# A change to a kernel

A Trainium2 kernel in Tile for eight cores. Each change is traced through the code before it is run; then its result is given, and at the end why.

## The inputs

From the reference program:

~~~python
D_MODEL = 1024
BATCH = 1
SEQ = 1024
DEPTH = 1
GLA_HEADS = 4
GLA_DK = 64
GLA_DV = 128
GLA_GATE_RANK = 16
GLA_GATE_TEMP = 16.0
GLA_CHUNK = 64
SWA_HEADS = 8
SWA_KV_HEADS = 2
SWA_HEAD_DIM = 64
SWA_WINDOW = 128
SWA_BLOCK = 128
PEER_HEADS = 8
PEER_N_KEYS = 128
PEER_N_EXPERTS = PEER_N_KEYS * PEER_N_KEYS
PEER_QUERY_DIM = 256
PEER_TOPK = 16
PEER_TOKEN_BLOCK = 128
RMS_EPS = 1e-6
GLA_QK_WIDTH = GLA_HEADS * GLA_DK
GLA_WIDTH = GLA_HEADS * GLA_DV
SWA_WIDTH = SWA_HEADS * SWA_HEAD_DIM
SWA_KV_WIDTH = SWA_KV_HEADS * SWA_HEAD_DIM
MIX_WIDTH = GLA_WIDTH + SWA_WIDTH
IN_WIDTH = 2 * GLA_QK_WIDTH + GLA_WIDTH + GLA_GATE_RANK + GLA_WIDTH + SWA_WIDTH + 2 * SWA_KV_WIDTH
kernel_name = "hymba_gla_swa_peer_adaln"
_drawn_inputs = setup_float32
def setup_float32(seed: int = 0) -> dict:
    key = jax.random.key(0)
    ks = jax.random.split(key, 24)
    f32 = jnp.float32
    n = lambda k, shape, sc: (jax.random.normal(k, shape, f32) * sc)
    gain = lambda k, shape: 1.0 + 0.02 * jax.random.normal(k, shape, f32)
    half = PEER_QUERY_DIM // 2
    return {
        "x": n(ks[0], (BATCH, SEQ, D_MODEL), 1.0),
        "c": n(ks[1], (BATCH, D_MODEL), 1.0),
        "w_ada": n(ks[2], (DEPTH, D_MODEL, 6 * D_MODEL), 0.5 * D_MODEL ** -0.5),
        "b_ada": n(ks[3], (DEPTH, 6 * D_MODEL), 0.02),
        "norm1_g": gain(ks[4], (DEPTH, D_MODEL)),
        "norm2_g": gain(ks[5], (DEPTH, D_MODEL)),
        "w_in": n(ks[6], (DEPTH, D_MODEL, IN_WIDTH), D_MODEL ** -0.5),
        "w_gla_alpha": n(ks[7], (DEPTH, GLA_GATE_RANK, GLA_QK_WIDTH), GLA_GATE_RANK ** -0.5),
        "b_gla_alpha": n(ks[8], (DEPTH, GLA_QK_WIDTH), 0.1),
        "gla_norm_g": gain(ks[9], (DEPTH, GLA_WIDTH)),
        "swa_sinks": n(ks[10], (DEPTH, SWA_HEADS), 0.5),
        "swa_norm_g": gain(ks[11], (DEPTH, SWA_WIDTH)),
        "w_out": n(ks[12], (DEPTH, MIX_WIDTH, D_MODEL), MIX_WIDTH ** -0.5),
        "w_peer_q": n(ks[13], (DEPTH, D_MODEL, PEER_HEADS * PEER_QUERY_DIM), D_MODEL ** -0.5),
        "peer_keys_1": n(ks[14], (DEPTH, PEER_N_KEYS, half), half ** -0.5),
        "peer_keys_2": n(ks[15], (DEPTH, PEER_N_KEYS, half), half ** -0.5),
        "peer_u": n(ks[16], (DEPTH, PEER_N_EXPERTS, D_MODEL), D_MODEL ** -0.5),
        "peer_v": n(ks[17], (DEPTH, PEER_N_EXPERTS, D_MODEL), 0.2),
        "final_g": gain(ks[18], (D_MODEL,)),
    }
def setup_float32(seed=0):
    import zlib
    import numpy as np
    out = dict(_drawn_inputs(seed))
    spreads = {}
    factors = {'norm1_g': 7.195,
     'norm2_g': 64.0,
     'b_gla_alpha': 8.0,
     'gla_norm_g': 22.964,
     'swa_sinks': 200.0,
     'swa_norm_g': 64.0,
     'final_g': 26.028}
    for name, (base, spread) in spreads.items():
        noise = np.random.default_rng([zlib.crc32(name.encode()), seed]).standard_normal(out[name].shape)
        drawn = base * np.exp(spread * noise) if base else spread * noise
        out[name] = __import__('jax').numpy.asarray(drawn.astype(out[name].dtype))
    for name, factor in factors.items():
        out[name] = (out[name] * factor).astype(out[name].dtype)
    return out
def setup_inputs():
    return {k: jnp.asarray(v).astype(jnp.bfloat16) for k, v in setup_float32(0).items()}
~~~

## The kernel

This version passes the check below. Parts that the changes do not touch are left out, as marked.

~~~python
import numpy as np
import concourse.bass as bass
from concourse import mybir
BF = mybir.dt.bfloat16
F32 = mybir.dt.float32
I32 = mybir.dt.int32
F16 = mybir.dt.float16
F32R = mybir.dt.float32r
AF = mybir.ActivationFunctionType
OP = mybir.AluOpType
AX = mybir.AxisListType
CORES = ("core_a", "core_b", "hbm")
GROUPS = [list(range(8))]
P = 128
NEG = -3.0e38
SH = 16.0
SH2 = 64.0
def input_shard_spec():
    return {
        "w_ada": (None, None, CORES),
        "b_ada": (None, CORES),
        "peer_u": (None, CORES, None),
        "peer_v": (None, CORES, None),
    }
def _cand_pairs():
    return [(i, j) for i in range(16) for j in range(16) if (i + 1) * (j + 1) <= 16]
def kernel(tc, ins, outs):
    nc = tc.nc
    out = outs[0]
    A = {k: v for k, v in ins.items()}
# ... lines 31 to 44 left out
    NCAND = len(pairs)
# ... lines 46 to 49 left out
    with es:
# ... lines 51 to 54 left out
        def mm_tile(name="mm"):
            return ps.tile([P, 512], F32, name=name, tag="mm", bufs=2)
        def tp_tile(name="tp", dt=BF):
            return ps.tile([P, 1024], dt, name=name, tag="tp", bufs=2)
        def tu_tile(dt=BF, name="tu"):
            return ps.tile([P, 1024 if dt == BF else 512], dt, name=name, tag="tu", bufs=2)
        def acc_tile(name="acc"):
            return ps.tile([P, 512], F32, name=name, tag="acc", bufs=2)
        def xchg(dst, src, repeat=None, rearrange=None):
            with tc.collective(replica_groups=GROUPS, shared_outs=[dst], sems=1) as cc:
                (recv,) = cc.sems
                inc = cc.remote_dma_broadcast_einops(dst, src, remote_sem=recv, repeat=repeat, rearrange=rearrange)
                cc.wait_inc(recv, inc, acquire=[dst])
                return cc.last_trigger
        def after(later, earlier, sync=True):
            tc.add_manual_dep(later.ins, earlier.ins.name, mybir.DependencyInfo(
                mybir.DependencyClass.Sync if sync else mybir.DependencyClass.NoSync, mybir.DependencyReason.DATA))
        nc.scalar.preload_act_table_set("natural_log_exp_and_others")
        pid = nc.sync.partition_id()
        identf = const.tile([P, P], F32, name="identf")
        nc.scalar.dma_start(out=identf[:], in_=ident_tab[:, :])
        identb = const.tile([P, P], BF, name="identb")
        nc.vector.tensor_copy(identb[:], identf[:])
        identh = const.tile([P, P], F16, name="identh")
        nc.vector.tensor_copy(identh[:], identf[:])
        onesb = const.tile([P, P], BF, name="onesb")
        nc.vector.memset(onesb[:], 1.0)
        eps = const.tile([P, 1], F32, name="eps")
        nc.vector.memset(eps[:], 1e-6)
        cols = const.tile([P, 40], F32, name="cols")
        modc = const.tile([P, 48], F32, name="modc")
        gs1 = const.tile([P, 8], F32, name="gs1")
        gs2 = const.tile([P, 8], F32, name="gs2")
        x1T = const.tile([P, 8, P], F32, name="x1T")
        h2T = const.tile([P, 8, P], F16, name="h2T")
        gate1s = const.tile([P, 8], F32, name="gate1s")
        shift2s = const.tile([P, 8], F32, name="shift2s")
        UT = utp.tile([P, 16, 8, P], BF, name="UT", tag="ut")
        def rs_exp(dst, src, tmp, scale):
            nc.scalar.activation(tmp, src, AF.Ln, bias=eps[:, 0:1], scale=scale)
            nc.scalar.activation(dst, tmp, AF.Exp, scale=-0.5)
        iota_i = const.tile([P, P], I32, name="iota_i")
        nc.gpsimd.iota(iota_i[:], pattern=[[1, P]], base=0, channel_multiplier=0)
        iotab = const.tile([P, P], BF, name="iotab")
        nc.gpsimd.iota(iotab[:], pattern=[[1, P]], base=0, channel_multiplier=0, allow_small_or_imprecise_dtypes=True)
        rank2 = const.tile([P, 16, 16], BF, name="rank2")
        nc.gpsimd.iota(rank2[:], pattern=[[1, 16], [0, 16]], base=0, channel_multiplier=0, allow_small_or_imprecise_dtypes=True)
        codei = const.tile([P, NCAND], I32, name="codei")
        nc.gpsimd.dma_start(out=codei[:], in_=code_tab[0].partition_broadcast(P))
        fr = tc.sbuf_pool(name="front", bufs=1)
        front = fr.__enter__()
        crow = front.tile([8, P], BF, name="crow")
        nc.sync.dma_start(out=crow[:, :], in_=A["c"][0].rearrange("(r p) -> r p", p=P))
        wada = slots.tile([P, 8, 768], BF, name="wada", tag="ws")
        wsrc = A["w_ada"][0].rearrange("(k p) n -> p k n", p=P)
        nc.scalar.dma_start(out=wada[:, :, 0:384], in_=wsrc[:, :, 0:384])
        xn = front.tile([P, 2, 1024], BF, name="xn", tag="f4b")
# ... lines 112 to 115 left out
        rows = front.tile([14, P], BF, name="rows")
        rows2 = front.tile([18, P], BF, name="rows2")
        nc.scalar.dma_start(out=rows[0:6, :], in_=A["b_ada"][0].rearrange("(r p) -> r p", p=P))
        nc.scalar.dma_start(out=rows[6:14, :], in_=A["norm1_g"][0].rearrange("(r p) -> r p", p=P))
        for r0, nr, name in ((16, 2, "b_gla_alpha"), (0, 8, "norm2_g"), (8, 4, "gla_norm_g"), (12, 4, "swa_norm_g")):
            nc.gpsimd.dma_start(out=rows2[r0:r0 + nr, :], in_=A[name][0].rearrange("(r p) -> r p", p=P))
        win = slots.tile([P, 8, 2320], BF, name="win", tag="big")
        isrc = A["w_in"][0].rearrange("(k p) n -> p k n", p=P)
        nc.sync.dma_start(out=win[:, :, 2064:2192], in_=isrc[:, :, 2064:2192])
        nc.sync.dma_start(out=win[:, :, 1552:1808], in_=isrc[:, :, 1552:1808])
        dneg = front.tile([P, 256], F32, name="dneg")
        nc.sync.dma_start(out=dneg[:], in_=swa_tab[bass.ds(pid * 128, 128), :])
        pmask = front.tile([P, 8], F32, name="pmask")
        nc.sync.dma_start(out=pmask[:], in_=pm_tab[bass.ds(pid, 1), :].squeeze(0).partition_broadcast(P))
        walpha = front.tile([16, 256], BF, name="walpha")
        nc.gpsimd.dma_start(out=walpha[:], in_=A["w_gla_alpha"][0])
        causal = front.tile([P, P], F32, name="causal")
        nc.gpsimd.dma_start(out=causal[:], in_=causal_tab[:, :])
        sinkb = front.tile([P, 8], BF, name="sinkb")
        nc.gpsimd.dma_start(out=sinkb[:], in_=A["swa_sinks"][0].partition_broadcast(P))
        bias_s = front.tile([P, 8, 256], F32, name="bias_s")
        cps = tp_tile("cps")
        nc.tensor.transpose(cps[:, 0:8], crow[:, :], identb[0:8, 0:8])
        nc.vector.tensor_copy(cols[:, 0:8], cps[:, 0:8])
        ccol = cols[:, 0:8]
        sc1 = front.tile([P, 8], F32, name="sc1")
        nc.vector.tensor_scalar(sc1[:], ccol, -1.0, 80.0, OP.mult, OP.min)
        nc.scalar.activation(sc1[:], sc1[:], AF.Exp)
        nc.vector.tensor_scalar(sc1[:], sc1[:], 1.0, None, OP.add)
        nc.vector.reciprocal(sc1[:], sc1[:])
        nc.vector.tensor_mul(sc1[:], sc1[:], ccol)
        ck = front.tile([P, 8, 2], BF, name="ck")
# ... lines 148 to 150 left out
        nc.tensor.transpose(rps[:, 0:14], rows[:, :], identb[0:14, 0:14])
        nc.vector.tensor_copy(cols[:, 34:40], rps[:, 0:6])
        nc.vector.tensor_copy(cols[:, 8:16], rps[:, 6:14])
        mps = acc_tile("mps")
        for j in range(6):
# ... lines 156 to 158 left out
        modm = front.tile([P, 6], F32, name="modm")
        mv = mps[:, 0:12].rearrange("p (j t) -> p j t", t=2)
        nc.vector.tensor_tensor(modm[:], mv[:, :, 0], cols[:, 34:40], OP.add)
        nc.vector.tensor_tensor(modm[:], mv[:, :, 1], modm[:], OP.add)
        modall = front.tile([P, 8, 6], F32, name="modall")
        sent = xchg(modall[:], modm[:], repeat="R p f -> S p R f")
        for a, b in ((1808, 2064), (256, 1040), (2192, 2320), (0, 256), (1040, 1552)):
            after(nc.sync.dma_start(out=win[:, :, a:b], in_=isrc[:, :, a:b]), sent)
        wout = slots.tile([P, 8, 1024], BF, name="wout", tag="ws")
        after(nc.sync.dma_start(out=wout[:], in_=A["w_out"][0].rearrange("(k p) n -> p k n", p=P)), sent)
        kn = front.tile([P, 2, P], BF, name="kn")
        after(nc.sync.dma_start(out=kn[:, 0, :], in_=A["peer_keys_1"][0]), sent)
        after(nc.sync.dma_start(out=kn[:, 1, :], in_=A["peer_keys_2"][0]), sent)
        keysT = const.tile([P, 2, P], BF, name="keysT")
        usrc = A["peer_u"][0].rearrange("(e p) (k d) -> p e k d", p=P, k=8)
        after(nc.sync.dma_start(out=UT[:, 0:2, :, :], in_=usrc[:, 0:2, :, :]), sent)
        def turn_u(e, behind=None):
            ups = tu_tile(name="ups")
            for k in range(8):
                tr = nc.tensor.transpose(ups[:, 128 * k:128 * k + 128], UT[:, e, k, :], identb[:])
                if behind is not None and k == 0:
                    after(tr, behind, sync=False)
            for hh in range(2):
                cp = nc.scalar.copy if hh else nc.vector.tensor_copy
                cp(UT[:, e, 4 * hh:4 * hh + 4, :].rearrange("p k t -> p (k t)"), ups[:, 512 * hh:512 * hh + 512])
        sqj = front.tile([P, 2, 1024], BF, name="sqj", tag="f4a")
        rsx = front.tile([P, 2], F32, name="rsx")
        rsd = front.tile([P, 2], F32, name="rsd")
        dg = front.tile([P, 2, 2, P], BF, name="dg")
        nc.scalar.activation(sqj[:, 1, :], xn[:, 1, :], AF.Square, accum_out=rsx[:, 1:2])
        nc.vector.tensor_tensor_reduce(sqj[:, 0, :], xn[:, 0, :], xn[:, 0, :], 1.0, 0.0, OP.mult, OP.add, rsx[:, 0:1])
        rs_exp(rsd[:], rsx[:], rsx[:], 1.0 / 1024)
        for t in range(2):
# ... lines 192 to 194 left out
        for k2 in range(4):
            xp = mm_tile("xp") if k2 < 2 else tu_tile(F32, "xp")
            for k in (2 * k2, 2 * k2 + 1):
                for t in range(2):
# ... lines 199 to 204 left out
        shift2, scale2, gate2 = modc[:, 24:32], modc[:, 32:40], modc[:, 40:48]
        nc.vector.tensor_scalar(gs1[:], scale1, 1.0, 1.0 / SH, OP.add, OP.mult)
        nc.vector.tensor_tensor(gs1[:], gs1[:], cols[:, 8:16], OP.mult)
        shift1s = front.tile([P, 8], F32, name="shift1s")
        nc.vector.tensor_scalar(shift1s[:], shift1, 1.0 / SH, None, OP.mult)
        hT = front.tile([P, 8, 256], F16, name="hT")
        for k in range(8):
            if k % 2:
                hlast = nc.vector.tensor_scalar(hT[:, k, :], xr[k], gs1[:, k:k + 1], shift1s[:, k:k + 1], OP.mult, OP.add)
            else:
                nc.scalar.activation(hT[:, k, :], xr[k], AF.Identity, bias=shift1s[:, k:k + 1], scale=gs1[:, k:k + 1])
        for h in range(8):
            after(nc.vector.tensor_scalar(bias_s[:, h, :], dneg[:], float(2.0 ** -(h + 1)), None, OP.mult), hlast, sync=False)
        OWN = slice(128, 256)
        def projT(dst, lhs, tok):
            for k in range(8):
                nc.tensor.matmul(dst, lhs(k), hT[:, k, tok], start=(k == 0), stop=(k == 7))
        def proj(dst, a, b, tok):
            for k in range(8):
                nc.tensor.matmul(dst, hT[:, k, tok], win[:, k, a:b], start=(k == 0), stop=(k == 7))
        qsp = front.tile([P, 8, P], F32R, name="qsp")
        nc.gpsimd.memset(qsp[:].bitcast(F32), 0.0)
        pQ = mm_tile("pQ")
        for j in range(4):
# ... lines 229 to 232 left out
        for g in range(2):
            for u in range(2):
                nc.scalar.activation(qspv[64 * g:64 * g + 64, g, u], pqv[64 * u:64 * u + 64, 2 * g:2 * g + 2], AF.Copy, scale=0.125 * SH)
        pKs = mm_tile("pKs")
        projT(pKs[:, 0:256], lambda k: win[:, k, 2064:2192], slice(0, 256))
        ksT = front.tile([P, 256], F32R, name="ksT")
        nc.vector.tensor_scalar(ksT[:], pKs[:, 0:256], SH, None, OP.mult)
        sink = front.tile([P, 8], F32, name="sink")
        after(nc.vector.tensor_copy(sink[:], sinkb[:]), modin, sync=False)
        rps2 = tp_tile("rps2")
        after(nc.tensor.transpose(rps2[:, 0:18], rows2[:, :], identb[0:18, 0:18]), hlast, sync=False)
        nc.vector.tensor_copy(cols[:, 16:34], rps2[:, 0:18])
        nc.vector.tensor_scalar(gs2[:], scale2, 1.0, 1.0 / SH2, OP.add, OP.mult)
        nc.vector.tensor_tensor(gs2[:], gs2[:], cols[:, 16:24], OP.mult)
        nc.vector.tensor_scalar(shift2s[:], shift2, 1.0 / SH2, None, OP.mult)
        nc.vector.tensor_scalar(gate1s[:], gate1, SH, None, OP.mult)
        xT = front.tile([P, 8, P], BF, name="xT")
        xps = tp_tile("xps")
        for k in range(8):
            after(nc.tensor.transpose(xps[:, 128 * k:128 * k + 128], xn[:, 1, 128 * k:128 * k + 128], identb[:]), hlast, sync=False)
        nc.vector.tensor_copy(xT[:].rearrange("p k t -> p (k t)"), xps[:])
        pK = mm_tile("pK")
# ... lines 255 to 258 left out
        aT = front.tile([16, P], F32, name="aT")
        nc.vector.tensor_scalar(aT[:], pA[0:16, 0:128], SH, None, OP.mult)
        walf = front.tile([16, 256], F32, name="walf")
        after(nc.vector.tensor_copy(walf[:], walpha[:]), modin, sync=False)
        pZ = acc_tile("pZ")
        for p in range(2):
            nc.tensor.matmul(pZ[:, 128 * p:128 * p + 128], walf[:, 128 * p:128 * p + 128], aT[:], start=True, stop=True)
        kT = front.tile([P, 2, P], F32, name="kT")
        nc.vector.tensor_scalar(kT[:].rearrange("p a b -> p (a b)"), pK[:, 0:256], SH, None, OP.mult)
        za = front.tile([P, 2, P], F32, name="za")
        zm = front.tile([P, 2, P], F32, name="zm")
        for p in range(2):
            bcol = cols[:, 32 + p:33 + p]
            nc.scalar.activation(za[:, p, :], pZ[:, 128 * p:128 * p + 128], AF.Abs, bias=bcol)
            nc.vector.tensor_scalar(zm[:, p, :], pZ[:, 128 * p:128 * p + 128], bcol, 0.0, OP.add, OP.min)
        nc.scalar.activation(za[:], za[:], AF.Exp, scale=-1.0)
        nc.scalar.activation(za[:], za[:], AF.Ln, bias=1.0)
        nc.vector.tensor_sub(zm[:], zm[:], za[:])
        cs = front.tile([P, 2, P], F32, name="cs")
        onesf = front.tile([P, P], F32, name="onesf")
        nc.vector.memset(onesf[:], 1.0)
        for p in range(2):
            nc.vector.tensor_tensor_scan(cs[:, p, :], onesf[:], zm[:, p, :], 0.0, OP.mult, OP.add)
        scs = bias_s
        mx = front.tile([P, 8], F32, name="mx")
        for hp in range(4):
            pSc = tu_tile(F32, "pSc")
            for u in range(2):
                h = 2 * hp + u
                nc.tensor.matmul(pSc[:, 256 * u:256 * u + 256], qsp[:, h, :], ksT[:], start=True, stop=True)
            for u in range(2):
                h = 2 * hp + u
                nc.vector.tensor_tensor_reduce(scs[:, h, :], pSc[:, 256 * u:256 * u + 256], bias_s[:, h, :], 1.0, NEG,
                                               OP.add, OP.max, mx[:, h:h + 1])
        pV = mm_tile("pV")
        proj(pV[:], 512, 1024, OWN)
        pay = front.tile([P, 260], F32, name="pay")
        nc.vector.memset(pay[:, 258:260], 0.0)
        last = front.tile([P, 2], F32, name="last")
        nc.vector.tensor_scalar(last[:], cs[:, :, 127], 1.0 / 16, None, OP.mult)
        kh = front.tile([P, 2, P], F32, name="kh")
        for p in range(2):
            khx = nc.scalar.activation(kh[:, p, :], cs[:, p, :], AF.Exp, bias=last[:, p:p + 1], scale=-1.0 / 16)
        khm = nc.vector.tensor_mul(kh[:], kh[:], kT[:])
        nc.vector.tensor_copy(pay[:, 256:258], cs[:, :, 127])
        vg = front.tile([P, 512], F32R, name="vg")
        vgc = nc.scalar.mul(vg[:], pV[:], SH)
        after(vgc, khx, sync=False)
        pKh = acc_tile("pKh")
        for p in range(2):
            nc.tensor.transpose(pKh[:, 128 * p:128 * p + 128], kh[:, p, :], identf[:])
        khT = front.tile([P, 256], F32R, name="khT")
        nc.vector.tensor_copy(khT[:], pKh[:, 0:256])
        for p in range(2):
            pS = acc_tile("pS")
            nc.tensor.matmul(pS[:, 0:256], khT[:, 128 * p:128 * p + 128], vg[:, 256 * p:256 * p + 256], start=True, stop=True)
            nc.vector.tensor_copy(pay[0:64, 128 * p:128 * p + 128], pS[0:64, 0:128])
            nc.vector.tensor_copy(pay[64:128, 128 * p:128 * p + 128], pS[64:128, 128:256])
        allst = front.tile([P, 8, 260], F32, name="allst")
        sent2 = xchg(allst[:], pay[:], repeat="R p f -> S p R f")
        after(nc.sync.dma_start(out=UT[:, 2:8, :, :], in_=usrc[:, 2:8, :, :]), sent2)
        pQg = acc_tile("pQg")
        for p in range(2):
            projT(pQg[:, 128 * p:128 + 128 * p], lambda k, p=p: win[:, k, 128 * p:128 + 128 * p], OWN)
        qT = front.tile([P, 2, P], F32, name="qT")
        nc.scalar.activation(qT[:].rearrange("p a b -> p (a b)"), pQg[:, 0:256], AF.Copy, scale=0.125 * SH)
        bm = front.tile([P, 2, 8], F32, name="bm")
        nc.vector.tensor_tensor(bm[:], allst[:, :, 256:258].rearrange("p r a -> p a r"),
                                pmask[:].unsqueeze(1).to_broadcast([P, 2, 8]), OP.mult)
        pr = front.tile([P, 2, 8], F32, name="pr")
        for p in range(2):
            nc.vector.tensor_tensor_scan(pr[:, p, :], onesf[:, 0:8], bm[:, p, :], 0.0, OP.mult, OP.add)
        wst = front.tile([P, 2, 8], F32, name="wst")
        nc.vector.tensor_tensor(wst[:], pr[:, :, 7:8].to_broadcast([P, 2, 8]), pr[:], OP.subtract)
        nc.scalar.activation(wst[:], wst[:], AF.Exp, scale=1.0 / 16)
        nc.vector.tensor_tensor(wst[:], wst[:], pmask[:].unsqueeze(1).to_broadcast([P, 2, 8]), OP.mult)
        state = front.tile([P, 2, P], F32, name="state")
        str_ = front.tile([P, 2, P], F32R, name="str_")
        for p in range(2):
            nc.vector.tensor_scalar(state[:, p, :], allst[:, 0, 128 * p:128 * p + 128], wst[:, p, 0:1], None, OP.mult)
            for r in range(1, 7):
                nc.vector.scalar_tensor_tensor((state if r < 6 else str_)[:, p, :], allst[:, r, 128 * p:128 * p + 128], wst[:, p, r:r + 1],
                                               state[:, p, :], OP.mult, OP.add)
        pVs = mm_tile("pVs")
        for b in range(2):
            proj(pVs[:, 128 * b:128 * b + 128], 2192, 2320, slice(128 * b, 128 * b + 128))
        vs = front.tile([P, 256], F16, name="vs")
        after(nc.vector.tensor_copy(vs[:], pVs[:, 0:256]), khm, sync=False)
        pR = mm_tile("pR")
        proj(pR[:], 1040, 1552, OWN)
        rg = front.tile([P, 512], F32, name="rg")
        sil = front.tile([P, 512], F32, name="sil")
        nc.vector.tensor_tensor(mx[:], mx[:], sink[:], OP.max)
        nmx = front.tile([P, 8], F32, name="nmx")
        nc.vector.tensor_scalar(nmx[:], mx[:], -1.0, None, OP.mult)
        esink = front.tile([P, 8], F32, name="esink")
        nc.vector.tensor_add(esink[:], sink[:], nmx[:])
        nc.scalar.activation(esink[:], esink[:], AF.Exp)
        pexp = front.tile([P, 8, 256], F16, name="pexp", tag="f4a")
        den = front.tile([P, 8], F32, name="den")
# ... lines 359 to 362 left out
        pT = front.tile([P, 16, P], F16, name="pT", tag="f4b")
        for g in range(2):
            tps = tp_tile("tps", F16)
            for i in range(8):
                h, b = 4 * g + i // 2, i % 2
                nc.tensor.transpose(tps[:, 128 * i:128 * i + 128], pexp[:, h, 128 * b:128 * b + 128], identh[:])
            cp = nc.scalar.copy if g else nc.vector.tensor_copy
            cp(pT[:, 8 * g:8 * g + 8, :].rearrange("p a b -> p (a b)"), tps[:])
        pO = acc_tile("pO")
        for h in range(8):
# ... lines 373 to 375 left out
        osw = front.tile([P, 8, 64], F32, name="osw")
        nc.vector.scalar_tensor_tensor(osw[:], pO[:].rearrange("p (h d) -> p h d", d=64), SH,
                                       den[:].unsqueeze(2).to_broadcast([P, 8, 64]), OP.mult, OP.mult)
        junk = front.tile([P, 512], F32, name="junk")
        sss = front.tile([P, 1], F32, name="sss")
        nc.scalar.activation(junk[:], osw[:].rearrange("p a b -> p (a b)"), AF.Square, accum_out=sss[:])
        rss = front.tile([P, 1], F32, name="rss")
        rs_exp(rss[:], sss[:], sss[:], 1.0 / 512)
        mixo = front.tile([P, 1024], F16, name="mixo")
        nc.vector.tensor_scalar(mixo[:, 512:1024], osw[:].rearrange("p a b -> p (a b)"), rss[:, 0:1], 1.0 / SH, OP.mult, OP.mult)
        nc.vector.tensor_scalar(rg[:], pR[:], SH, None, OP.mult)
        nc.vector.tensor_scalar(sil[:], rg[:], -1.0, 80.0, OP.mult, OP.min)
        nc.scalar.activation(sil[:], sil[:], AF.Exp)
        nc.scalar.activation(sil[:], sil[:], AF.Ln, bias=1.0)
        nc.scalar.activation(sil[:], sil[:], AF.Exp, scale=-1.0)
        nc.vector.scalar_tensor_tensor(sil[:], sil[:], 1.0 / SH, rg[:], OP.mult, OP.mult)
        mid = cs[:].rearrange("p a (i t) -> p a i t", t=32)[:, :, :, 15]
        qi = front.tile([P, 2, 4, 32], F32, name="qi")
        nc.gpsimd.tensor_tensor(qi[:], cs[:].rearrange("p a (i t) -> p a i t", t=32),
                                mid.unsqueeze(3).to_broadcast([P, 2, 4, 32]), OP.subtract)
        nc.gpsimd.tensor_scalar(qi[:], qi[:], 960.0, None, OP.min)
        nc.scalar.activation(qi[:], qi[:], AF.Exp, scale=1.0 / 16)
        qpad = front.tile([P, 2, 2, P], F32R, name="qpad")
        qbp = front.tile([P, 2, 2, P], F32R, name="qbp")
        nc.gpsimd.memset(qpad[:].bitcast(F32), 0.0)
        nc.gpsimd.memset(qbp[:].bitcast(F32), 0.0)
        qe = front.tile([P, 2, P], F32, name="qe")
        nc.scalar.activation(qe[:], cs[:], AF.Exp, scale=1.0 / 16)
        for u in range(2):
            r = slice(64 * u, 64 * u + 64)
            nc.vector.tensor_tensor(qpad[r, :, u, :], qi[r].rearrange("p a i t -> p a (i t)"), qT[r], OP.mult)
            nc.vector.tensor_tensor(qbp[r, :, u, :], qe[r], qT[r], OP.mult)
        kd = front.tile([P, 2, 4, P], F32, name="kd")
        ki = front.tile([P, 2, 4, P], F32R, name="ki")
        kd0 = nc.vector.tensor_tensor(kd[:], mid.unsqueeze(3).to_broadcast([P, 2, 4, P]),
                                cs[:].unsqueeze(2).to_broadcast([P, 2, 4, P]), OP.subtract)
        after(kd0, khm, sync=False)
        nc.vector.tensor_scalar(kd[:], kd[:], 960.0, None, OP.min)
        nc.scalar.activation(kd[:], kd[:], AF.Exp, scale=1.0 / 16)
        nc.vector.tensor_tensor(ki[:], kd[:], kT[:].unsqueeze(2).to_broadcast([P, 2, 4, P]), OP.mult)
        pAt = mm_tile("pAt")
        for p in range(2):
# ... lines 418 to 420 left out
        at = front.tile([P, 4, P], F32R, name="at")
        nc.vector.tensor_tensor(at[:], pAt[:].rearrange("p (h t) -> p h t", t=P),
                                causal[:].unsqueeze(1).to_broadcast([P, 4, P]), OP.mult)
        oT = front.tile([P, 8, P], F16, name="oT")
        pY = [mm_tile("pY") for _ in range(2)]
        def half_out(k0, first):
            ops = tp_tile("ops", F16)
            for k in range(4):
                nc.tensor.transpose(ops[:, 128 * k:128 * k + 128], mixo[:, 128 * (k0 + k):128 * (k0 + k) + 128], identh[:])
            opv = ops[:, 0:512].rearrange("p (k t) -> p k t", t=P)
            nc.vector.tensor_tensor(oT[:, k0:k0 + 2, :], opv[:, 0:2, :], cols[:, 24 + k0:26 + k0].unsqueeze(2).to_broadcast([P, 2, P]), OP.mult)
            for k in range(2, 4):
                nc.scalar.activation(oT[:, k0 + k, :], opv[:, k, :], AF.Copy, scale=cols[:, 24 + k0 + k:25 + k0 + k])
            for j in range(8):
                for k in range(k0, k0 + 4):
                    nc.tensor.matmul(pY[j // 4][:, 128 * (j % 4):128 * (j % 4) + 128], wout[:, k, 128 * j:128 * j + 128], oT[:, k, :],
                                     start=(first and j % 4 == 0 and k == k0), stop=(not first and k == k0 + 3), skip_group_check=True)
        half_out(4, True)
        kps = tu_tile(name="kps")
        for s in range(2):
            nc.tensor.transpose(kps[:, 128 * s:128 * s + 128], kn[:, s, :], identb[:])
        nc.vector.tensor_copy(keysT[:].rearrange("p a b -> p (a b)"), kps[:, 0:256])
        pG = acc_tile("pG")
        for h in range(4):
            d = pG[:, 128 * h:128 * h + 128]
            nc.tensor.matmul(d, at[:, h, :], vg[:, 128 * h:128 * h + 128], start=True, stop=False)
            nc.tensor.matmul(d, qbp[:, h // 2, h % 2, :], str_[:, h // 2, :], start=False, stop=True)
        ssg = front.tile([P, 4], F32, name="ssg")
        rsg = front.tile([P, 4], F32, name="rsg")
        gsl = front.tile([P, 512], F32, name="gsl")
        for h in range(4):
            hs = slice(128 * h, 128 * h + 128)
            nc.scalar.activation(junk[:, hs], pG[:, hs], AF.Square, accum_out=ssg[:, h:h + 1])
        nc.vector.tensor_tensor(gsl[:], pG[:], sil[:], OP.mult)
        rs_exp(rsg[:], ssg[:], ssg[:], 1.0 / 128)
        for h in range(4):
            hs = slice(128 * h, 128 * h + 128)
            if h % 2:
                nc.vector.tensor_scalar(mixo[:, hs], gsl[:, hs], rsg[:, h:h + 1], None, OP.mult)
            else:
                nc.scalar.activation(mixo[:, hs], gsl[:, hs], AF.Copy, scale=rsg[:, h:h + 1])
        half_out(0, False)
        sq2 = front.tile([P, 8, P], BF, name="sq2")
        xg = front.tile([P, 8, P], F32, name="xg", tag="f4a")
        for j in range(8):
# ... lines 466 to 468 left out
            if j % 2:
                nc.scalar.activation(xg[:, j, :], x1T[:, j, :], AF.Copy, scale=gs2[:, j:j + 1])
            else:
                nc.gpsimd.tensor_scalar(xg[:, j, :], x1T[:, j, :], gs2[:, j:j + 1], None, OP.mult)
        ss2 = acc_tile("ss2")
        for j in range(8):
            nc.tensor.matmul(ss2[:, 0:128], onesb[:], sq2[:, j, :], start=(j == 0), stop=(j == 7))
        rs2 = front.tile([P, P], F32, name="rs2")
        rs2t = front.tile([P, P], F32, name="rs2t")
        rs_exp(rs2[:], ss2[:, 0:128], rs2t[:], 1.0 / 1024)
        ht = front.tile([P, 8, P], F32, name="ht", tag="f4b")
        for a in (0, 4):
            nc.vector.tensor_tensor(ht[:, a:a + 4, :], xg[:, a:a + 4, :], rs2[:].unsqueeze(1).to_broadcast([P, 4, P]), OP.mult)
        for j in range(4):
            nc.scalar.activation(h2T[:, j, :], ht[:, j, :], AF.Identity, bias=shift2s[:, j:j + 1])
        nc.vector.tensor_tensor(h2T[:, 4:8, :], ht[:, 4:8, :], shift2s[:, 4:8].unsqueeze(2).to_broadcast([P, 4, P]), OP.add)
        wq = slots.tile([P, 8, 2048], BF, name="wq", tag="big")
        qsrc = A["w_peer_q"][0].rearrange("(k p) n -> p k n", p=P)
        for t in range(4):
            after(nc.sync.dma_start(out=wq[:, :, 512 * t:512 * t + 512], in_=qsrc[:, :, 512 * t:512 * t + 512]), sent2)
        after(nc.sync.dma_start(out=UT[:, 8:12, :, :], in_=usrc[:, 8:12, :, :]), sent2)
        for e in range(8):
            turn_u(e)
        fr.__exit__(None, None, None)
        b2 = es.enter_context(tc.sbuf_pool(name="back", bufs=1, reuse_waits="tile"))
        h2all = b2.tile([P, 8, 8, P], F16, name="h2all")
        sent3 = xchg(h2all[:], h2T[:], repeat="R p k t -> S p R k t")
        after(nc.sync.dma_start(out=UT[:, 12:16, :, :], in_=usrc[:, 12:16, :, :]), sent3)
        qTp = b2.tile([P, 16, P], F16, name="qTp", tag="r4")
        pk = b2.tile([P, 16, P], F32, name="pk", tag="r8")
        def q_group(g):
            pq = mm_tile("pq")
            for c4 in range(4):
                c = 4 * g + c4
                for k in range(8):
                    nc.tensor.matmul(pq[:, 128 * c4:128 * c4 + 128], wq[:, k, 128 * c:128 * c + 128], h2T[:, k, :],
                                     start=(k == 0), stop=(k == 7))
            nc.scalar.copy(qTp[:, 4 * g:4 * g + 4, :].rearrange("p a b -> p (a b)"), pq[:])
        def s_group(g):
            psc = acc_tile("psc")
            for c4 in range(4):
                c = 4 * g + c4
                nc.tensor.matmul(psc[:, 128 * c4:128 * c4 + 128], qTp[:, c, :], keysT[:, c % 2, :], start=True, stop=True)
            nc.vector.scalar_tensor_tensor(pk[:, 4 * g:4 * g + 4, :].bitcast(I32),
                                           psc[:].rearrange("p (a b) -> p a b", b=P).bitcast(I32), -128,
                                           iota_i[:].unsqueeze(1).to_broadcast([P, 4, P]), OP.bitwise_and, OP.bitwise_or)
        for g in range(5):
            if g < 4:
                q_group(g)
            if g > 0:
                s_group(g - 1)
        for e in range(8, 12):
            turn_u(e)
        GA = b2.tile([P, 16, 8, P], BF, name="GA")
        gemm1 = {}
        def up(hf, e):
            pu = mm_tile("pu")
            for k in range(8):
                mmi = nc.tensor.matmul(pu[:], UT[:, e, k, :], h2all[:, :, k, 64 * hf:64 * hf + 64],
                                       start=(k == 0), stop=(k == 7))
            gl = nc.scalar.activation(GA[:, e, :, 64 * hf:64 * hf + 64], pu[:].rearrange("p (r t) -> p r t", t=64), AF.Gelu, scale=SH2)
            gemm1[hf, e] = (mmi, gl)
        for e in range(12):
            up(0, e)
            if e in (5, 7, 9, 11):
                turn_u(10 + e // 2, gemm1[0, e][0])
        v = b2.tile([P, 16, 16], F32, name="v")
        for c in range(16):
            tmpv = b2.tile([P, P], F32, name="tmpv", tag="tmpv", bufs=2)
# ... lines 538 to 540 left out
        ixi = b2.tile([P, 16, 16], I32, name="ixi")
        nc.vector.tensor_scalar(ixi[:], v[:].bitcast(I32), 127, None, OP.bitwise_and)
        vv = v[:].rearrange("p (h s) i -> p h s i", s=2)
        cand = b2.tile([P, 8, NCAND], F32, name="cand")
        pos = 0
        for i0, i1, nj in ((0, 1, 16), (1, 2, 8), (2, 3, 5), (3, 4, 4), (4, 5, 3), (5, 8, 2), (8, 16, 1)):
            ni = i1 - i0
            dst = cand[:, :, pos:pos + ni * nj].rearrange("p h (i j) -> p h i j", j=nj)
            nc.vector.tensor_tensor(dst, vv[:, :, 0, i0:i1].unsqueeze(3).to_broadcast([P, 8, ni, nj]),
                                    vv[:, :, 1, 0:nj].unsqueeze(2).to_broadcast([P, 8, ni, nj]), OP.add)
            pos += ni * nj
        nc.vector.scalar_tensor_tensor(cand[:].bitcast(I32), cand[:].bitcast(I32), -256,
                                       codei[:].unsqueeze(1).to_broadcast([P, 8, NCAND]), OP.bitwise_and, OP.bitwise_or)
        sel = b2.tile([P, 8, 16], F32, name="sel")
        for h in range(8):
            tmpc = b2.tile([P, NCAND], F32, name="tmpc", tag="tmpc", bufs=2)
# ... lines 557 to 559 left out
        rij = b2.tile([P, 2, 8, 16], I32, name="rij")
# ... lines 561 to 563 left out
        rijb = b2.tile([P, 2, 8, 16], BF, name="rijb")
        nc.vector.tensor_copy(rijb[:], rij[:])
        ge = b2.tile([P, 8, 16], F32, name="ge")
        nc.vector.tensor_tensor(ge[:], sel[:], sel[:, :, 0:1].to_broadcast([P, 8, 16]), OP.subtract)
        after(nc.scalar.activation(ge[:], ge[:], AF.Exp, scale=SH2), gemm1[0, 7][1], sync=False)
        gsum = b2.tile([P, 8], F32, name="gsum")
        nc.vector.tensor_reduce(gsum[:], ge[:], AX.X, OP.add)
        nc.vector.reciprocal(gsum[:], gsum[:])
        nc.vector.tensor_tensor(ge[:], ge[:], gsum[:].unsqueeze(2).to_broadcast([P, 8, 16]), OP.mult)
        ixd = b2.tile([P, 2, 8, 16, 2], BF, name="ixd")
        for d in range(2):
            nc.vector.tensor_copy(ixd[:, :, :, :, d], ixi[:].rearrange("p (h s) i -> p s h i", s=2))
        ee = b2.tile([P, 2, 8, 16], F32, name="ee")
        ohs = b2.tile([P, 2, 8, 16, 16], BF, name="ohs", tag="r8b")
        for s, eng in ((0, nc.vector), (1, nc.vector)):
            oh = ohs[:, s]
            nc.vector.tensor_tensor(oh, rank2[:].unsqueeze(1).to_broadcast([P, 8, 16, 16]),
                              rijb[:, s].unsqueeze(2).to_broadcast([P, 8, 16, 16]), OP.is_equal)
            ohp = oh.rearrange("p h i (k d) -> p (h i) k d", d=2)
            eng.tensor_tensor(ohp, ohp, ixd[:, s].rearrange("p h i d -> p (h i) d").unsqueeze(2).to_broadcast([P, 128, 8, 2]), OP.mult)
            for n in (8, 4, 2):
                eng.tensor_tensor(oh[:, :, 0:n, :], oh[:, :, 0:n, :], oh[:, :, n:2 * n, :], OP.add)
            eng.tensor_tensor(ee[:, s], oh[:, :, 0, :], oh[:, :, 1, :], OP.add)
        pT3 = acc_tile("pT3")
        tr0 = nc.tensor.transpose(pT3[:, 0:128], ee[:, 0].rearrange("p a b -> p (a b)"), identf[:])
        after(tr0, gemm1[0, 11][0], sync=False)
        nc.tensor.transpose(pT3[:, 128:256], ee[:, 1].rearrange("p a b -> p (a b)"), identf[:])
        nc.tensor.transpose(pT3[:, 256:384], ge[:].rearrange("p a b -> p (a b)"), identf[:])
        egT = b2.tile([P, 3, P, 2], BF, name="egT")
# ... lines 593 to 595 left out
        for ch in range(4):
            gsend = slots.tile([P, 8, 16, 32], BF, name="gsend", tag="gs", bufs=1)
            gv = gsend[:].rearrange("p s e t -> p (s e) t")
            if ch % 2:
                oo = slots.tile([P, 2, 32, 64, 2], BF, name="oo", tag="ws")
                o12 = [oo[:, 0], oo[:, 1]]
            else:
                o12 = [b2.tile([P, 32, 64, 2], BF, name="o12", tag=("r8", "r8b")[t])[:] for t in range(2)]
            for t in range(2):
                nc.vector.tensor_tensor(o12[t], iotab[:].rearrange("p (e d) -> p e d", d=2).unsqueeze(1).to_broadcast([P, 32, 64, 2]),
                                        egT[:, t, 32 * ch:32 * ch + 32, :].unsqueeze(2).to_broadcast([P, 32, 64, 2]), OP.is_equal)
            nc.vector.tensor_tensor(o12[0], o12[0],
                                    egT[:, 2, 32 * ch:32 * ch + 32, :].unsqueeze(2).to_broadcast([P, 32, 64, 2]), OP.mult)
            for q4 in range(8):
                pg = acc_tile("pg")
                for i in range(4):
                    t = 4 * q4 + i
                    nc.tensor.matmul(pg[:, 128 * i:128 * i + 128], o12[1][:, t].rearrange("p e d -> p (e d)"),
                                     o12[0][:, t].rearrange("p e d -> p (e d)"), start=True, stop=True)
                nc.scalar.copy(gv[:, :, 4 * q4:4 * q4 + 4], pg[:].rearrange("p (t e) -> p e t", e=P))
            gr = b2.tile([P, 8, 16, 32], BF, name="gr", tag="gr", bufs=3)
            xchg(gr[:], gsend[:], rearrange="R p S e t -> S p R e t")
# ... lines 618 to 625 left out
        V = slots.tile([P, 16, 1024], BF, name="V", tag="big")
# ... lines 627 to 629 left out
        fgb = b2.tile([P, 1024], BF, name="fgb")
        nc.sync.dma_start(out=fgb[:], in_=A["final_g"][:].partition_broadcast(P))
        warmed = nc.scalar.preload_act_table_set("natural_log_exp_and_others")
        after(warmed, lastgelu, sync=False)
        oview = out[0].rearrange("(r t) d -> t r d", r=8)
        pp = utp.tile([P, 2, 64 * P], BF, name="pp", tag="ut")
# ... lines 636 to 638 left out
        fos = b2.tile([64, 2, 1024], BF, name="fos", tag="r4")
        def part(ci, n):
            t0, nt, parts = chunks[ci]
            tk = slice(t0, t0 + nt)
            if n == 0:
                live[ci] = ([acc_tile("pf") if ci % 2 else tu_tile(F32, "pf") for _ in range(2)], b2.tile([64, 4], F32, name="fs", tag="fs", bufs=2),
# ... lines 645 to 659 left out
            sm = b2.tile([P, 4, 4, nt], F32, name="sm", tag=("r8", "r8b")[n % 2])
# ... lines 661 to 665 left out
            return smv
        def turn(ci, n, smv):
            t0, nt, parts = chunks[ci]
            fin, fs, fo = live[ci]
            j0, nj = sum(parts[:n]), parts[n]
            f0, fp = 128 * (j0 % 4), fin[j0 // 4]
            for j in range(nj):
                tr = nc.tensor.transpose(fp[0:nt, f0 + 128 * j:f0 + 128 * j + 128], smv[:, 0, j, :], identf[:])
            turned.append(tr)
            nc.scalar.activation(fo[0:nt, 128 * j0:128 * (j0 + nj)], fp[0:nt, f0:f0 + 128 * nj], AF.Square, accum_out=fs[0:nt, n:n + 1])
            nc.vector.tensor_tensor(fp[0:nt, f0:f0 + 128 * nj], fp[0:nt, f0:f0 + 128 * nj], fgb[0:nt, 128 * j0:128 * (j0 + nj)], OP.mult)
        def finish(ci):
            t0, nt, parts = chunks[ci]
            fin, fs, fo = live[ci]
            f1 = b2.tile([64, 1], F32, name="f1", tag="f1", bufs=2)
            nc.vector.tensor_reduce(f1[0:nt, :], fs[0:nt, 0:len(parts)], AX.X, OP.add)
            nc.scalar.activation(f1[0:nt, :], f1[0:nt, :], AF.Ln, bias=eps[0:nt, 0:1], scale=1.0 / 1024)
            nc.scalar.activation(f1[0:nt, :], f1[0:nt, :], AF.Exp, scale=-0.5)
            nc.scalar.activation(fo[0:nt, 0:512], fin[0][0:nt, :], AF.Copy, scale=f1[0:nt, 0:1])
            nc.vector.tensor_scalar(fo[0:nt, 512:1024], fin[1][0:nt, :], f1[0:nt, 0:1], None, OP.mult)
            foall = slots.tile([64, 8, 1024], BF, name="foall", tag="ws")
            xchg(foall[0:nt], fo[0:nt], repeat="R p f -> S p R f")
            nc.sync.dma_start(out=oview[t0:t0 + nt], in_=foall[0:nt])
# ... lines 689 to 700 left out
~~~

## The check

Each version is built for the chip and then run in the instruction-level simulator with its race detector on. The run must end, and the outputs must be finite and agree with the reference within bounds. A version can fail by a data race, a semaphore race, a deadlock, NaN or inf, wrong values, a read of memory that it has not written, or a refusal by the build. The simulator fills memory that was never written with NaN and refuses most reads of bytes that still belong to an earlier tile. Tile gives a tile its slot at its first write; tiles of one tag take their slots in the order in which the code first writes them, while other ready work may be reordered; a deadlock over slots is found when the kernel is built.

## Change 1, to the kernel above

~~~diff
--- before.py
+++ after.py
@@ -172,14 +172,14 @@
         keysT = const.tile([P, 2, P], BF, name="keysT")
         usrc = A["peer_u"][0].rearrange("(e p) (k d) -> p e k d", p=P, k=8)
         after(nc.sync.dma_start(out=UT[:, 0:2, :, :], in_=usrc[:, 0:2, :, :]), sent)
-        def turn_u(e, behind=None):
+        def turn_u(e, behind=None, pool=False):
             ups = tu_tile(name="ups")
             for k in range(8):
                 tr = nc.tensor.transpose(ups[:, 128 * k:128 * k + 128], UT[:, e, k, :], identb[:])
                 if behind is not None and k == 0:
                     after(tr, behind, sync=False)
             for hh in range(2):
-                cp = nc.scalar.copy if hh else nc.vector.tensor_copy
+                cp = nc.gpsimd.tensor_copy if pool else nc.scalar.copy if hh else nc.vector.tensor_copy
                 cp(UT[:, e, 4 * hh:4 * hh + 4, :].rearrange("p k t -> p (k t)"), ups[:, 512 * hh:512 * hh + 512])
         sqj = front.tile([P, 2, 1024], BF, name="sqj", tag="f4a")
         rsx = front.tile([P, 2], F32, name="rsx")
@@ -292,15 +292,15 @@
                                                OP.add, OP.max, mx[:, h:h + 1])
         pV = mm_tile("pV")
         proj(pV[:], 512, 1024, OWN)
-        pay = front.tile([P, 260], F32, name="pay")
-        nc.vector.memset(pay[:, 258:260], 0.0)
+        pay = front.tile([P, 264], BF, name="pay")
+        nc.vector.memset(pay[:, 260:264], 0.0)
         last = front.tile([P, 2], F32, name="last")
         nc.vector.tensor_scalar(last[:], cs[:, :, 127], 1.0 / 16, None, OP.mult)
         kh = front.tile([P, 2, P], F32, name="kh")
         for p in range(2):
             khx = nc.scalar.activation(kh[:, p, :], cs[:, p, :], AF.Exp, bias=last[:, p:p + 1], scale=-1.0 / 16)
         khm = nc.vector.tensor_mul(kh[:], kh[:], kT[:])
-        nc.vector.tensor_copy(pay[:, 256:258], cs[:, :, 127])
+        nc.vector.tensor_copy(pay[:, 256:260].bitcast(F32), cs[:, :, 127])
         vg = front.tile([P, 512], F32R, name="vg")
         vgc = nc.scalar.mul(vg[:], pV[:], SH)
         after(vgc, khx, sync=False)
@@ -314,7 +314,7 @@
             nc.tensor.matmul(pS[:, 0:256], khT[:, 128 * p:128 * p + 128], vg[:, 256 * p:256 * p + 256], start=True, stop=True)
             nc.vector.tensor_copy(pay[0:64, 128 * p:128 * p + 128], pS[0:64, 0:128])
             nc.vector.tensor_copy(pay[64:128, 128 * p:128 * p + 128], pS[64:128, 128:256])
-        allst = front.tile([P, 8, 260], F32, name="allst")
+        allst = front.tile([P, 8, 264], BF, name="allst")
         sent2 = xchg(allst[:], pay[:], repeat="R p f -> S p R f")
         after(nc.sync.dma_start(out=UT[:, 2:8, :, :], in_=usrc[:, 2:8, :, :]), sent2)
         pQg = acc_tile("pQg")
@@ -323,7 +323,7 @@
         qT = front.tile([P, 2, P], F32, name="qT")
         nc.scalar.activation(qT[:].rearrange("p a b -> p (a b)"), pQg[:, 0:256], AF.Copy, scale=0.125 * SH)
         bm = front.tile([P, 2, 8], F32, name="bm")
-        nc.vector.tensor_tensor(bm[:], allst[:, :, 256:258].rearrange("p r a -> p a r"),
+        nc.vector.tensor_tensor(bm[:], allst[:, :, 256:260].bitcast(F32).rearrange("p r a -> p a r"),
                                 pmask[:].unsqueeze(1).to_broadcast([P, 2, 8]), OP.mult)
         pr = front.tile([P, 2, 8], F32, name="pr")
         for p in range(2):
@@ -383,12 +383,12 @@
         rs_exp(rss[:], sss[:], sss[:], 1.0 / 512)
         mixo = front.tile([P, 1024], F16, name="mixo")
         nc.vector.tensor_scalar(mixo[:, 512:1024], osw[:].rearrange("p a b -> p (a b)"), rss[:, 0:1], 1.0 / SH, OP.mult, OP.mult)
-        nc.vector.tensor_scalar(rg[:], pR[:], SH, None, OP.mult)
-        nc.vector.tensor_scalar(sil[:], rg[:], -1.0, 80.0, OP.mult, OP.min)
+        nc.vector.tensor_copy(rg[:], pR[:])
+        nc.vector.tensor_scalar(sil[:], rg[:], -SH, 80.0, OP.mult, OP.min)
         nc.scalar.activation(sil[:], sil[:], AF.Exp)
         nc.scalar.activation(sil[:], sil[:], AF.Ln, bias=1.0)
         nc.scalar.activation(sil[:], sil[:], AF.Exp, scale=-1.0)
-        nc.vector.scalar_tensor_tensor(sil[:], sil[:], 1.0 / SH, rg[:], OP.mult, OP.mult)
+        nc.gpsimd.tensor_tensor(sil[:], sil[:], rg[:], OP.mult)
         mid = cs[:].rearrange("p a (i t) -> p a i t", t=32)[:, :, :, 15]
         qi = front.tile([P, 2, 4, 32], F32, name="qi")
         nc.gpsimd.tensor_tensor(qi[:], cs[:].rearrange("p a (i t) -> p a i t", t=32),
@@ -428,8 +428,9 @@
             for k in range(4):
                 nc.tensor.transpose(ops[:, 128 * k:128 * k + 128], mixo[:, 128 * (k0 + k):128 * (k0 + k) + 128], identh[:])
             opv = ops[:, 0:512].rearrange("p (k t) -> p k t", t=P)
-            nc.vector.tensor_tensor(oT[:, k0:k0 + 2, :], opv[:, 0:2, :], cols[:, 24 + k0:26 + k0].unsqueeze(2).to_broadcast([P, 2, P]), OP.mult)
-            for k in range(2, 4):
+            if not first:
+                nc.vector.tensor_tensor(oT[:, k0:k0 + 2, :], opv[:, 0:2, :], cols[:, 24 + k0:26 + k0].unsqueeze(2).to_broadcast([P, 2, P]), OP.mult)
+            for k in range(0 if first else 2, 4):
                 nc.scalar.activation(oT[:, k0 + k, :], opv[:, k, :], AF.Copy, scale=cols[:, 24 + k0 + k:25 + k0 + k])
             for j in range(8):
                 for k in range(k0, k0 + 4):
@@ -487,7 +488,7 @@
         for t in range(4):
             after(nc.sync.dma_start(out=wq[:, :, 512 * t:512 * t + 512], in_=qsrc[:, :, 512 * t:512 * t + 512]), sent2)
         after(nc.sync.dma_start(out=UT[:, 8:12, :, :], in_=usrc[:, 8:12, :, :]), sent2)
-        for e in range(8):
+        for e in range(4):
             turn_u(e)
         fr.__exit__(None, None, None)
         b2 = es.enter_context(tc.sbuf_pool(name="back", bufs=1, reuse_waits="tile"))
@@ -517,7 +518,7 @@
                 q_group(g)
             if g > 0:
                 s_group(g - 1)
-        for e in range(8, 12):
+        for e in range(4, 12):
             turn_u(e)
         GA = b2.tile([P, 16, 8, P], BF, name="GA")
         gemm1 = {}
~~~

### Trace

**Step 1. The hunks in order.**
- `turn_u` gains `pool=False`. It touches the engine of the two PSUM to `UT` copies, tag `tu`.
- `pay` goes from `[P, 260]` F32 to `[P, 264]` BF. The memset moves to 260:264, and the log-decay sums are written at 256:260 through `.bitcast(F32)`.
- `allst` goes to `[P, 8, 264]` BF. The exchange call itself is unchanged.
- `bm` reads `allst[:, :, 256:260].bitcast(F32)`.
- `rg` becomes an unscaled copy of `pR`. `sil` is scaled by `-SH`, and the final product moves to GpSimd without the `1/SH`.
- `half_out(4, True)` does all four scalings on ScalarE.
- The early `turn_u` loop covers 0..3, and the later one covers 4..11.

**Step 2. Can GpSimd meet a PSUM operand in `turn_u`?**
`ups` comes from `tu_tile`, which is PSUM, and the Trainium skill (PSUM page) says GpSimd can never access it. So `pool=True` would be refused by the build. The call sites are `turn_u(e)` twice and `turn_u(10 + e // 2, gemm1[0, e][0])`, whose second argument is `behind`. Unchanged lines cannot use a name that this change introduces. `pool` stays False everywhere. The expression then parses as `nc.scalar.copy if hh else nc.vector.tensor_copy`, the old choice. The branch is dead.

**Step 3. Are all bytes of `pay` written before the send?**
A row is 264·2 = 528 bytes.
- p=0: columns 0:128 for partitions 0:64 and for 64:128.
- p=1: columns 128:256 for the same two halves.
- `pay[:, 256:260].bitcast(F32)`: bytes 512..519, two fp32 values, matching the shape `[P, 2]` of `cs[:, :, 127]`.
- memset 260:264: bytes 520..527.

The total is 528, with no gap and no overlap. Byte 512 is a multiple of 4, so the fp32 operand meets the alignment rule. Nothing unwritten is sent.

**Step 4. Does the receiver read the same bytes?**
Sender R lands in `allst[:, R, :]`, at byte 528·R. The decay words start at 528·R + 512: 512 for R=0, 2096 for R=3, 4208 for R=7, all divisible by 4. The slice `[P, 8, 4]` in BF becomes `[P, 8, 2]` in F32. Its row step of 264 bf16 elements is 132 fp32 elements, a whole number. The rearrange to `p a r` gives `[P, 2, 8]`, equal to `bm` and to the broadcast `pmask`. Both sides of the exchange have 264 elements of one dtype, so einops shapes agree. The state reads use `128 * p:128 * p + 128`, at most column 255, so no fp32 half-word is read as bf16 by an engine.

Is a width-changing bitcast on this strided slice accepted? The last dimension is contiguous and divides evenly, so the view is well defined. The builder's code for it is not visible.

**Step 5. Do fp32 halves travelling as bf16 make NaN?**
A low half of a fp32 word can have the bf16 NaN pattern, about one in 256, so among 128·2·8 words some will. The exchange has equal dtypes, hence no cast, and is a byte copy. The engine reads back at F32, where the values are finite. Whether the simulator inspects DMA payloads as numbers cannot be settled from the code; this remains a small risk.

**Step 6. Is a bf16 state accurate enough?**
The rounding is relative, at most 2^-8 and usually less, per received state. The accumulation stays fp32: `state` is F32, `str_` is F32R, and `wst` comes from the exact fp32 decay. The decay over a 128-token block is strong, because `cs` sums log-sigmoids of large gates, so the carried state matters mostly in early tokens of each block. The error passes through the norm into the router, where a close top-16 choice could move. The softmax weights change continuously, so a small drift is expected. There is no wrong scale here: the bf16 exponent range equals fp32's.

**Step 7. Is the silu still the same number?**
Before: `rg = SH·pR`, sigmoid of `rg`, product times `1/SH`, giving `sigmoid(SH·pR)·pR`. Now: `rg = pR`, exponent argument `min(-SH·pR, 80)`, product `sil·rg`, the same value, since 16 is a power of two. All three operands of the GpSimd product are SBUF F32 tiles in `front`. `rg` has no other printed reader.

The GpSimd neighbours are the `qi` subtract and min, which touch other tiles. The previous writer of `sil` is ScalarE and the later reader is VectorE (`gsl`), so Tile places both semaphores. The skill's warning about Q7 cores concerns reading partitions written by another core; this product is partition by partition. It closes.

**Step 8. Are the ScalarE columns right in `half_out(4, True)`?**
With k0=4, k runs 0..3 and the scale is `cols[:, 28:29]` up to `cols[:, 31:32]`. Rows 12:16 of `rows2` hold `swa_norm_g`, and `cols[:, 16:34]` takes them at 28..31. The old VectorE call used 28:30 for the first two. `oT[:, 4..7]` is fully written. For k0=0, VectorE does 0..1 and ScalarE 2..3, as before. Reading F16 from PSUM is allowed to ScalarE.

**Step 9. Does the moved turning leave a block unturned or jam `tu`?**
- Early: 0, 1, 2, 3. Late: 4..11.
- Inside the first GEMM, e=5,7,9,11 give 12, 13, 14, 15.

Each block is turned once. `up(0, 4)` follows `turn_u(4)` in the code, so it reads the turned block. The loads `UT[:, 2:8]` and `UT[:, 8:12]` precede both loops, and `UT` and `identb` are not in `front`, so the pool exit does not matter.

For slots, `ups` number n takes one of two buffers, freed by its two copies. Those copies wait on its transposes. `q_group` and `s_group` use `mm` and `acc`, so nothing between holds `tu`. No cycle forms.

**Step 10. Space.**
`pay` falls from 1040 to 528 bytes and `allst` from 8320 to 4224; no pool grows.

**Step 11. Weighing.**
No certain fault was found. The riskiest new access is the fp32 view of `allst`, closed by `pay[:, 256:260].bitcast(F32)`, written at the same byte 512 of each 528-byte row. What remains is, first, a possible objection to the payload's bit patterns or the strided bitcast, then the bf16 state rounding. The forecast is a pass.

Verdict before the run: it passes the check (chance of passing: 77 in 100).

### Result

The version produced NaN or inf.

~~~text
concourse.bass_interp.WorkerFailure: Worker process crashed during simulation: 2 (exit code 1), 3 (exit code 1)
Worker 2 raised bass_rust.NonfiniteError: pay_474 has 2 nan elements, 0.005918560606060606%
(The other workers' errors are in this exception's `raised`, and on stderr.)
~~~

## Trying a fix

Step 5 names it: 2 of worker 2's 128·264 = 33792 `pay` elements are NaN, matching the percentage; low halves of fp32 decay words form them in the BF view. F32 `pay` and `allst`, with the bf16 states as views, keep every sent word finite.

~~~diff
--- before.py
+++ after.py
@@ -293,6 +293,7 @@
         pV = mm_tile("pV")
         proj(pV[:], 512, 1024, OWN)
-        pay = front.tile([P, 264], BF, name="pay")
-        nc.vector.memset(pay[:, 260:264], 0.0)
+        pay = front.tile([P, 132], F32, name="pay")
+        payb = pay[:].bitcast(BF)
+        nc.vector.memset(pay[:, 130:132], 0.0)
         last = front.tile([P, 2], F32, name="last")
         nc.vector.tensor_scalar(last[:], cs[:, :, 127], 1.0 / 16, None, OP.mult)
@@ -301,5 +302,5 @@
             khx = nc.scalar.activation(kh[:, p, :], cs[:, p, :], AF.Exp, bias=last[:, p:p + 1], scale=-1.0 / 16)
         khm = nc.vector.tensor_mul(kh[:], kh[:], kT[:])
-        nc.vector.tensor_copy(pay[:, 256:260].bitcast(F32), cs[:, :, 127])
+        nc.vector.tensor_copy(pay[:, 128:130], cs[:, :, 127])
         vg = front.tile([P, 512], F32R, name="vg")
         vgc = nc.scalar.mul(vg[:], pV[:], SH)
@@ -313,7 +314,8 @@
             pS = acc_tile("pS")
             nc.tensor.matmul(pS[:, 0:256], khT[:, 128 * p:128 * p + 128], vg[:, 256 * p:256 * p + 256], start=True, stop=True)
-            nc.vector.tensor_copy(pay[0:64, 128 * p:128 * p + 128], pS[0:64, 0:128])
-            nc.vector.tensor_copy(pay[64:128, 128 * p:128 * p + 128], pS[64:128, 128:256])
-        allst = front.tile([P, 8, 264], BF, name="allst")
+            nc.vector.tensor_copy(payb[0:64, 128 * p:128 * p + 128], pS[0:64, 0:128])
+            nc.vector.tensor_copy(payb[64:128, 128 * p:128 * p + 128], pS[64:128, 128:256])
+        allst = front.tile([P, 8, 132], F32, name="allst")
+        allb = allst[:].bitcast(BF)
         sent2 = xchg(allst[:], pay[:], repeat="R p f -> S p R f")
         after(nc.sync.dma_start(out=UT[:, 2:8, :, :], in_=usrc[:, 2:8, :, :]), sent2)
@@ -324,5 +326,5 @@
         nc.scalar.activation(qT[:].rearrange("p a b -> p (a b)"), pQg[:, 0:256], AF.Copy, scale=0.125 * SH)
         bm = front.tile([P, 2, 8], F32, name="bm")
-        nc.vector.tensor_tensor(bm[:], allst[:, :, 256:260].bitcast(F32).rearrange("p r a -> p a r"),
+        nc.vector.tensor_tensor(bm[:], allst[:, :, 128:130].rearrange("p r a -> p a r"),
                                 pmask[:].unsqueeze(1).to_broadcast([P, 2, 8]), OP.mult)
         pr = front.tile([P, 2, 8], F32, name="pr")
@@ -336,7 +338,7 @@
         str_ = front.tile([P, 2, P], F32R, name="str_")
         for p in range(2):
-            nc.vector.tensor_scalar(state[:, p, :], allst[:, 0, 128 * p:128 * p + 128], wst[:, p, 0:1], None, OP.mult)
+            nc.vector.tensor_scalar(state[:, p, :], allb[:, 0, 128 * p:128 * p + 128], wst[:, p, 0:1], None, OP.mult)
             for r in range(1, 7):
-                nc.vector.scalar_tensor_tensor((state if r < 6 else str_)[:, p, :], allst[:, r, 128 * p:128 * p + 128], wst[:, p, r:r + 1],
+                nc.vector.scalar_tensor_tensor((state if r < 6 else str_)[:, p, :], allb[:, r, 128 * p:128 * p + 128], wst[:, p, r:r + 1],
                                                state[:, p, :], OP.mult, OP.add)
         pVs = mm_tile("pVs")
~~~

Rows stay 528 bytes, fully written, with decay at byte 512. An fp32 word made of two finite bf16 values takes its exponent from the upper one, so it is finite too; decay words are finite fp32. The new risk is the narrowing bitcast and slicing its view. The crash also hid all later work, chiefly the bf16 state rounding before the router and the moved silu product. These weigh less than the mended fault. Chance of passing: 84 in 100.

The patched version passed the check.

The run confirms that F32 rows with bf16 views pass, and that the narrowing views, the bf16 states and the moved silu stay within the bounds; no hunk was tested alone. It was not run on a chip. The patch only quiets the check: the same bytes stand at the same places in each 528-byte row. It gives up nothing of the change, and no other printed place needs mending.

## Why change 1 failed

The check's "NaN or inf" rule judged `pay` as bf16 elements, and a low half reads as NaN for 254 of 65536 patterns. F32 throughout protected the original kernel.

On a chip only the checker objects: source and destination dtypes match, so by the Trainium skill's DMA page there is no cast, and the F32 reads recover the same words (not run).

The trace in hindsight. Step 5 went wrong in its weighing. It found the mechanism, then wrote that the question "cannot be settled from the code; this remains a small risk". That assumed a lenient checker, although the check lists "NaN or inf" as a failure.

Its count holds: 128·2·8 words is what one `allst` receives and also what the eight senders' `pay` tiles hold together. If the low halves are evenly spread, that is about one NaN per core and eight over all cores, so a check of these tiles as bf16 would almost surely fire, and "small risk" did not follow from the count.

Step 11 then ranked this as leftover doubt behind a pass. It also named the fp32 view of `allst` as the riskiest new access, while the message names `pay`. Step 6's suspicion about bf16 state rounding is answered by the patched version, which keeps that rounding and passes. The byte sums in steps 3, 4 and 10 hold.

To carry over. When fp32 words are packed into a bf16 tile, list every access that views them as bf16, the exchange included, and estimate how many low halves read as NaN. Declaring the row fp32 and viewing the finite bf16 pairs through a bitcast avoids this.
